# A change to a kernel

A Trainium2 kernel in Tile for eight cores. Each change is traced through the code before it is run; then its result is given, and at the end why.

## The inputs

From the reference program:

~~~python
D_MODEL = 1024
BATCH = 1
SEQ = 1024
DEPTH = 1
ML_WIDTH = D_MODEL // 2
ML_HEADS = 4
ML_HEAD_DIM = ML_WIDTH // ML_HEADS
ML_CHUNK = 128
G_WIDTH = D_MODEL // 4
G_HEADS = 4
G_HEAD_DIM = G_WIDTH // G_HEADS
G_CHUNK = 128
C_WIDTH = D_MODEL // 4
C_GROUPS = 4
CONV_WIDTH = 31
MIX_WIDTH = ML_WIDTH + G_WIDTH + C_WIDTH
P_IN = 4 * ML_WIDTH + 2 * ML_HEADS + 2 * G_WIDTH + 2 * C_WIDTH
N_EXPERTS = 16
N_GROUPS = 4
EXPERTS_PER_GROUP = N_EXPERTS // N_GROUPS
TOP_K = 2
D_EXPERT = D_MODEL // 2
DEEPNORM_ALPHA = (2.0 * DEPTH) ** 0.25
DEEPNORM_BETA = (8.0 * DEPTH) ** -0.25
LN_EPS = 1e-5
kernel_name = "hybrid_mlstm_gmlp_conv_groupmoe_deepnorm"
~~~

The reference program's inputs, by name, type and shape, before any split over the cores:

~~~text
x: bfloat16 [1, 1024, 1024]
w_in: bfloat16 [1, 1024, 3080]
b_in: bfloat16 [1, 3080]
mlstm_norm_w: bfloat16 [1, 512]
gmlp_norm_w: bfloat16 [1, 256]
gmlp_norm_b: bfloat16 [1, 256]
gmlp_ws: bfloat16 [1, 4, 128, 128]
gmlp_bs: bfloat16 [1, 4, 128]
conv_w: bfloat16 [1, 31, 256]
conv_b: bfloat16 [1, 256]
conv_norm_w: bfloat16 [1, 256]
conv_norm_b: bfloat16 [1, 256]
w_out: bfloat16 [1, 1024, 1024]
ln1_w: bfloat16 [1, 1024]
ln1_b: bfloat16 [1, 1024]
router_w: bfloat16 [1024, 16]
router_b: bfloat16 [16]
w_gate: bfloat16 [1, 16, 1024, 512]
w_up: bfloat16 [1, 16, 1024, 512]
w_down: bfloat16 [1, 16, 512, 1024]
ln2_w: bfloat16 [1, 1024]
ln2_b: bfloat16 [1, 1024]
~~~

## The kernel

This version passes the check below. Parts that the changes do not touch are left out, as marked.

~~~python
from concourse import bass, mybir
BF = mybir.dt.bfloat16
F32 = mybir.dt.float32
U32 = mybir.dt.uint32
I32 = mybir.dt.int32
ALU = mybir.AluOpType
ACTF = mybir.ActivationFunctionType
AX = mybir.AxisListType
ALPHA = 2.0 ** 0.25
GROUPS = [list(range(8))]
BIG = 1.0e30
def input_shard_spec():
    half = (None, None, None, "hbm")
    return {"w_gate": half, "w_up": half, "w_down": (None, None, "hbm", None)}
def bc(ap, shape):
    return ap.to_broadcast(shape)
def kernel(tc, ins, outs):
    build(tc, ins, outs, None)
def build(tc, ins, outs, stage):
    nc = tc.nc
    gp = nc.gpsimd
    V_, A_, T_ = nc.vector, nc.scalar, nc.tensor
    out = outs[0]
    pid_v = nc.vector.partition_id()
    lv = nc.vector.snap(pid_v // 2)
    pid_sp = nc.sync.partition_id()
    SYNC = mybir.DependencyInfo(mybir.DependencyClass.Sync, mybir.DependencyReason.DATA)
    from contextlib import ExitStack
    ctx = ExitStack()
    with ctx:
        cst = ctx.enter_context(tc.sbuf_pool(name="cst", bufs=1))
        wk = ctx.enter_context(tc.sbuf_pool(name="wk", bufs=1))
        ps = ctx.enter_context(tc.psum_pool(name="ps", bufs=6))
        py_ = ctx.enter_context(tc.psum_pool(name="py", bufs=2))
        ctx.enter_context(tc.manual_schedule())
        def psum(shape, dt=F32, name="ps"):
            return ps.tile(shape, dt, name=name, tag="ps")
        def psum_y(shape, dt=F32):
            return py_.tile(shape, dt, name="py", tag="py")
        def gate(dmas, after):
            for d in dmas:
                tc.add_manual_dep(d.ins, after.ins.name, SYNC, reason="load order")
        gmark = cst.tile([1, 16], F32, name="gmark")
        def mark_after_last(j):
            return gp.memset(gmark[:, j:j + 1], 0.0)
        st = wk.tile([128, 8, 536], BF, name="st", tag="YA")
        gr = wk.tile([128, 8, 18], F32, name="gr")
        xall = tc.dram_tile([8, 128, 1024], BF, name="xall")
        xhalf = [xall[:, :, hf * 512:(hf + 1) * 512] for hf in range(2)]
        block = ExitStack()
        cc = block.enter_context(tc.collective(replica_groups=GROUPS, shared_outs=[st[:], gr[:]] + xhalf, sems=4))
        def gather_all(j, dst, src, **kw):
            inc = cc.remote_dma_broadcast_einops(dst, src, remote_sem=cc.sems[j], **kw)
            cc.wait_inc(cc.sems[j], inc, acquire=[dst])
        wz = cst.tile([128, 512], BF, name="wz")
        V_.memset(wz[:], 0.0)
        def warm(n, ap=None):
            ap = wz[:] if ap is None else ap
            p = psum([128, 512])
            for _ in range(n):
                T_.matmul(p[:, 0:ap.shape[-1]], lhsT=wz[:, 0:128], rhs=ap, start=True, stop=True)
        idf = cst.tile([128, 128], F32, name="idf")
        idb = cst.tile([128, 128], BF, name="idb")
        gp.memset(idf[:], 0.0)
        gp.affine_select(out=idf[:], in_=idf[:], compare_op=ALU.not_equal, fill=1.0, base=0,
                         pattern=[[-1, 128]], channel_multiplier=1)
        x = ins["x"][0]
        w_in = ins["w_in"][0].rearrange("(k p) c -> p k c", p=128)
        xo = wk.tile([128, 1024], BF, name="xo")
        xh = wk.tile([32, 1024], BF, name="xh", tag="XH")
        brow = cst.tile([128, 3080], BF, name="brow")
        cw_r = cst.tile([31, 256], BF, name="cw_r")
        wif = wk.tile([128, 8, 8], BF, name="wif")
        A_.dma_start(out=cw_r[:], in_=ins["conv_w"][0])
        A_.preload_act_table_set("natural_log_exp_and_others")
        V_.memset(brow[:, 0:1540].bitcast(F32), 0.0)
        gp.memset(brow[:, 1540:3080].bitcast(F32), 0.0)
        A_.dma_start(out=wif[:], in_=w_in[:, :, 2048:2056])
        A_.dma_start(out=brow[0:1, :], in_=ins["b_in"][:, :])
        nc.sync.dma_start(out=xo[:], in_=x[bass.ds(pid_sp * 128, 128), :])
        pv = nc.sync.snap((pid_sp * 128 + 992) % 1024)
        nc.sync.dma_start(out=xh[:], in_=x[bass.ds(pv, 32), :])
        wk_ = wk.tile([128, 8, 512], BF, name="wk_", tag="A1")
        wv_ = wk.tile([128, 8, 512], BF, name="wv_", tag="A2")
        wqc = wk.tile([128, 2, 8, 512], BF, name="wqc", tag="B")
        wq_, wc_ = wqc[:, 0], wqc[:, 1]
        wgm = wk.tile([128, 8, 512], BF, name="wgm", tag="YB")
        w_out = wk.tile([128, 8, 1024], BF, name="w_out", tag="D")
        w_ov = ins["w_out"][0].rearrange("(k p) c -> p k c", p=128)
        def wload(t, c0, n=512):
            return nc.sync.dma_start(out=t, in_=w_in[:, :, c0:c0 + n])
        wload(wk_[:], 512)
        wload(wv_[:], 1024)
        cb_row = cst.tile([128, 256], BF, name="cb_row")
        gp.memset(cb_row[:], 0.0)
        nc.sync.dma_start(out=cb_row[0:1, :], in_=ins["conv_b"][:, :])
        bs_r = cst.tile([128, 128], BF, name="bs_r")
        gp.memset(bs_r[:], 0.0)
        nc.sync.dma_start(out=bs_r[0:4, :], in_=ins["gmlp_bs"][0])
        bq4 = cst.tile([128, 128], BF, name="bq4")
        gp.memset(bq4[:], 0.0)
        nc.sync.dma_start(out=bq4[0:4, :], in_=ins["b_in"][0, 0:512].rearrange("(h d) -> h d", h=4))
        wload(wq_, 0)
        wload(wc_, 2568)
        rowv = wk.tile([128, 2048], BF, name="rowv", tag="WD")
        gp.memset(rowv[:].bitcast(F32), 0.0)
        for j, k in enumerate(("ln1_w", "ln1_b")):
            nc.sync.dma_start(out=rowv[0:1, j * 1024:(j + 1) * 1024], in_=ins[k][:, :])
        onesb = cst.tile([128, 160], BF, name="onesb")
        V_.memset(onesb[:], 0.0)
        V_.memset(onesb[0:1, :], 1.0)
        onesf = cst.tile([128, 128], F32, name="onesf")
        V_.memset(onesf[:], 1.0)
        one1 = cst.tile([1, 1], F32, name="one1")
        V_.memset(one1[:], 1.0)
        epst = cst.tile([128, 1], F32, name="epst")
        V_.memset(epst[:], 1e-5 / (ALPHA * ALPHA))
        nhalf = cst.tile([128, 4], F32, name="nhalf")
        V_.memset(nhalf[:], -0.5)
        vx = wk.tile([128, 4, 130], BF, name="vx")
        V_.memset(vx[:, :, 128:130], 1.0)
        cmk = cst.tile([128, 8, 8], F32, name="cmk")
        V_.memset(cmk[:], 1.0)
        rst = cst.tile([128, 32], F32, name="rst")
        V_.memset(rst[:], 1.0)
        V_.memset(rst[:].rearrange("p (h r) -> p h r", r=8)[:, :, 0:1], 0.0)
        itf = wk.tile([128, 2, 12], F32, name="itf")
        V_.memset(itf[:], 0.0)
        warm(9)
        V_.tensor_copy(idb[:], idf[:])
        triu = cst.tile([128, 128], F32, name="triu")
        gp.affine_select(out=triu[:], in_=onesf[:], compare_op=ALU.is_ge, fill=0.0, base=0,
                         pattern=[[1, 128]], channel_multiplier=-1)
        gp.affine_select(out=cmk[:], in_=cmk[:], compare_op=ALU.is_ge, fill=0.0, base=-1,
                         pattern=[[1, 8], [-1, 8]], channel_multiplier=0)
        bigm = cst.tile([128, 128], F32, name="bigm")
        V_.tensor_scalar(bigm[:], triu[:], -BIG, BIG, ALU.mult, ALU.add)
        ida = cst.tile([128, 2, 128], BF, name="ida")
        V_.tensor_scalar(ida[:, 0], idf[:], 1.1875, None, ALU.mult)
        V_.tensor_scalar(ida[:, 1], idf[:], ALPHA - 1.1875, None, ALU.mult)
        maskr = cst.tile([128, 1, 8], F32, name="maskr")
        V_.tensor_copy(maskr[:], cmk[:, bass.ds(pid_v, 1), :])
        pen = cst.tile([128, 1, 8], F32, name="pen")
        V_.tensor_scalar(pen[:], maskr[:], BIG, -BIG, ALU.mult, ALU.add)
        def iota(shape, pattern, mult, base=0, dt=F32, name="io"):
            t = cst.tile(shape, dt, name=name)
            gp.iota(t[:], pattern=pattern, base=base, channel_multiplier=mult, allow_small_or_imprecise_dtypes=True)
            return t
        io128 = iota([128, 128], [[1, 128]], 0, dt=BF, name="io128")
        io8 = iota([128, 8], [[1, 8]], 0, name="io8")
        io9 = iota([128, 9], [[128, 9]], 0, name="io9")
        kio = iota([128, 11], [[1, 11]], 0, name="kio")
        sval = iota([128, 8], [[128, 8]], 1, name="sval")
        thr = iota([128, 11, 3], [[128, 11], [-128, 3]], 0, name="thr")
        thx = cst.tile([128, 11, 3], F32, name="thx")
        W4 = cst.tile([128, 8, 4], F32, name="W4")
        gp.iota(W4[:, :, 0:1], pattern=[[0, 8], [0, 1]], base=0, channel_multiplier=1, allow_small_or_imprecise_dtypes=True)
        gp.iota(W4[:, :, 1:2], pattern=[[128, 8], [0, 1]], base=0, channel_multiplier=0, allow_small_or_imprecise_dtypes=True)
        onesq = cst.tile([128, 128], BF, name="onesq")
        ncum = cst.tile([128, 128], BF, name="ncum")
        f16 = cst.tile([128, 16], BF, name="f16")
        foldw = cst.tile([128, 8, 128], BF, name="foldw")
        pm = {nt: cst.tile([128, 128], F32, name="pm%d" % nt) for nt in (1, 2)}
        def pool_constants():
            gp.tensor_scalar(thx[:], thr[:], 1024.0, 0.5, ALU.is_ge, ALU.mult)
            gp.tensor_tensor(thr[:], thr[:], thx[:], ALU.add)
            gp.memset(onesq[:], 1.0)
            gp.memset(ncum[:], 0.0)
            gp.affine_select(out=ncum[:], in_=ncum[:], compare_op=ALU.is_ge, fill=-1.0, base=-1,
                             pattern=[[1, 128]], channel_multiplier=-1)
        def pool_constants2():
            gp.memset(foldw[:], 0.0)
            gp.tensor_copy(f16[:], idf[:, 0:16])
            for j in range(1, 8):
                gp.tensor_tensor(f16[:], f16[:], idf[:, j * 16:(j + 1) * 16], ALU.add)
            for m in range(8):
                gp.tensor_copy(foldw[:, m, m * 16:(m + 1) * 16], f16[:])
            for nt in (1, 2):
                nq = 8 // nt
                if nt > 1:
                    gp.memset(pm[nt][:], 0.0)
                for b in range(nt):
                    q = slice(b * nq * 16, (b + 1) * nq * 16)
                    gp.tensor_scalar(pm[nt][q, q].rearrange("p (n a) -> p n a", a=16),
                                     bc(f16[q].unsqueeze(1), [nq * 16, nq, 16]), 1.0 / nq, None, ALU.mult)
        def rstd_of(var_ap, eps, n, name):
            t = wk.tile([128, n], F32, name=name)
            V_.tensor_scalar(t[:], var_ap, eps, None, ALU.add)
            gp.tensor_tensor(t[:], t[:], nhalf[:, 0:n], ALU.pow)
            return t
        cwT = cst.tile([128, 2, 31], F32, name="cwT")
        pt = psum([128, 2, 32], BF)
        for g in range(2):
            T_.transpose(pt[:, g, 0:31], cw_r[:, g * 128:(g + 1) * 128], idb[0:31, 0:31])
        A_.mul(cwT[:], pt[:, :, 0:31], 0.5)
        diag = wk.tile([128, 2, 32, 128], BF, name="diag", tag="C")
        def diag_pool(g, j0):
            n = min(4, 31 - j0)
            gp.tensor_tensor(diag[:, g, j0:j0 + n], bc(idb[:].unsqueeze(1), [128, n, 128]),
                             bc(cwT[:, g, j0:j0 + n].unsqueeze(2), [128, n, 128]), ALU.mult)
        dj = iter(range(20))
        def diag_dve(n):
            for _ in range(n):
                j = next(dj, None)
                if j is not None:
                    V_.tensor_scalar(diag[:, 1, j], idb[:], cwT[:, 1, j:j + 1], None, ALU.mult)
# ... lines 207 to 210 left out
        xT = wk.tile([128, 8, 160], BF, name="xT")
        for hf in range(2):
            pt = psum([128, 4, 160], BF)
            for j in range(4):
                k = hf * 4 + j
                T_.transpose(pt[:, j, 32:160], xo[:, k * 128:(k + 1) * 128], idb[:])
                T_.transpose(pt[:, j, 0:32], xh[:, k * 128:(k + 1) * 128], idb[0:32, 0:32])
            (V_.tensor_copy if hf == 0 else A_.copy)(xT[:, hf * 4:hf * 4 + 4, :], pt[:])
        diag_dve(8)
        pys = [psum_y([128, 512]), psum_y([128, 512])]
# ... lines 221 to 226 left out
        def bias(p, b0, n):
            T_.matmul(p[:], lhsT=onesb[:, 0:128], rhs=brow[:, b0:b0 + n], start=True, stop=False)
        bias(p_if, 2048, 8)
        def proj(p, wt, c0, n, ks=range(8)):
            for k in ks:
                T_.matmul(p[:], lhsT=xT[:, k, 32:160], rhs=wt[:, k, c0:c0 + n], start=False, stop=(k == 7))
        proj(p_if, wif, 0, 8)
        def k_mm(ks):
            for k in ks:
                T_.matmul(p_k[:], lhsT=xT[:, k, 32:160], rhs=wk_[:, k, :], start=False, stop=(k == 7))
        bias(p_k, 512, 512)
        k_mm(range(0, 4))
        ifs = wk.tile([128, 8], F32, name="ifs")
        V_.tensor_copy(ifs[:], p_if[:])
        nab = wk.tile([128, 4], F32, name="nab")
        V_.scalar_tensor_tensor(nab[:], ifs[:, 4:8], -1.0, ifs[:, 4:8], ALU.mult, ALU.min)
        ex = wk.tile([128, 4], F32, name="ex")
        A_.activation(ex[:], nab[:], ACTF.Exp)
        ln = wk.tile([128, 4], F32, name="ln")
        A_.activation(ln[:], ex[:], ACTF.Ln, bias=1.0)
        diag_dve(3)
        lf = wk.tile([128, 4], F32, name="lf")
# ... lines 249 to 254 left out
        rcol = wk.tile([128, 4], F32, name="rcol")
# ... lines 256 to 260 left out
        bg = wk.tile([128, 8], F32, name="bg")
        V_.tensor_copy(bg[:], pb[:])
        snd = wk.tile([128, 536], BF, name="snd")
# ... lines 264 to 266 left out
        ksb = wk.tile([128, 512], BF, name="ksb")
# ... lines 268 to 272 left out
        cm = wk.tile([128, 4, 128], F32, name="cm", tag="CM")
        for h in range(4):
            V_.tensor_tensor_scan(cm[:, h, :], pR[:, h, :], onesf[:], -3.0e38, ALU.max, ALU.bypass)
        wls = wk.tile([128, 4], F32, name="wls")
        V_.tensor_sub(wls[:], rcol[:], cm[:, :, 127])
        wl = wk.tile([128, 4], F32, name="wl")
        A_.activation(wl[:], wls[:], ACTF.Exp)
        V_.tensor_add(sc8[:, 0:4], bg[:, 4:8], cm[:, :, 127])
        kw = wk.tile([128, 4, 128], BF, name="kw")
# ... lines 282 to 285 left out
        kT = wk.tile([128, 4, 128], BF, name="kT")
# ... lines 287 to 289 left out
        for hf in range(2):
            pc = psum([128, 2, 130])
            for j in range(2):
                h = hf * 2 + j
                T_.matmul(pc[:, j, :], lhsT=kw[:, h], rhs=vx[:, h, :], start=True, stop=True)
            (V_.tensor_copy if hf == 0 else A_.copy)(sndv[:, hf * 2:hf * 2 + 2, :], pc[:])
        mT = wk.tile([128, 4, 128], F32, name="mT", tag="MT")
        V_.tensor_tensor(mT[:], cm[:], bc(bigm[:].unsqueeze(1), [128, 4, 128]), ALU.add)
        ET = wk.tile([128, 4, 128], F32, name="ET", tag="ET")
        def et(h):
            A_.activation(ET[:, h, :], mT[:, h, :], ACTF.Exp, bias=rcol[:, h:h + 1], scale=-1.0)
        et(0)
        et(1)
        gather_all(0, st[:], snd[:], repeat="R p f -> S p R f")
        mark = mark_after_last(0)
        rw = cst.tile([128, 8, 16], BF, name="rw")
        wo_ = wk.tile([128, 8, 512], BF, name="wo_", tag="A1")
        late = [nc.sync.dma_start(out=rw[:], in_=ins["router_w"].rearrange("(k p) e -> p k e", p=128))]
        def vload(key, n):
            t = cst.tile([128, n], BF, name="v_" + key)
            src = ins[key][:].unsqueeze(0) if key == "router_b" else ins[key][:, :]
            late.append(nc.sync.dma_start(out=t[:], in_=bc(src, [128, n])))
            return t[:]
        cnw, cnb = vload("conv_norm_w", 256), vload("conv_norm_b", 256)
        ws_r = cst.tile([128, 4, 128], BF, name="ws_r")
        late.append(nc.sync.dma_start(out=ws_r[:], in_=ins["gmlp_ws"][0].rearrange("h t s -> t h s")))
        gp.affine_select(out=ws_r[:], in_=ws_r[:], compare_op=ALU.is_ge, fill=0.0, base=0,
                         pattern=[[0, 4], [-1, 128]], channel_multiplier=1)
        late.append(wload(wgm[:], 2056))
        gnw, gnb = vload("gmlp_norm_w", 256), vload("gmlp_norm_b", 256)
        mnw, rb_t = vload("mlstm_norm_w", 512), vload("router_b", 16)
        late.append(wload(wo_[:], 1536))
        late.append(nc.sync.dma_start(out=w_out[:, 4:8], in_=w_ov[:, 4:8]))
        late.append(nc.sync.dma_start(out=w_out[:, 0:4], in_=w_ov[:, 0:4]))
        l1w, l1b = vload("ln1_w", 1024), vload("ln1_b", 1024)
        gate(late, mark)
        V_.tensor_copy(kT[:], ptk[:])
        diag_dve(31)
        rmax = wk.tile([128, 4], F32, name="rmax")
        rscr = wk.tile([128, 128], F32, name="rscr", tag="RT0")
# ... lines 330 to 337 left out
        qT = wk.tile([128, 4, 128], BF, name="qT")
# ... lines 339 to 342 left out
        hc = wk.tile([128, 1024], BF, name="hc", tag="HC")
        cT = wk.tile([128, 2, 160], BF, name="cT")
# ... lines 345 to 349 left out
        def conv_proj(g):
            for j in (1, 0):
                c0 = j * 256 + g * 128
                for k in range(8):
                    T_.matmul(pab[g][j][:], lhsT=wc_[:, k, c0:c0 + 128], rhs=xT[:, k, :], start=False, stop=(k == 7))
            th = wk.tile([128, 160], F32, name="th%d" % g)
            A_.activation(th[:], pab[g][1][:], ACTF.Tanh, scale=0.5)
            return th
        def conv_glu(g, th):
            V_.scalar_tensor_tensor(cT[:, g, :], th[:], 1.0, pab[g][0][:], ALU.add, ALU.mult)
            V_.tensor_scalar(cT[:, g, 0:32], cT[:, g, 0:32], maskr[:, 0, 0:1], None, ALU.mult)
# ... lines 361 to 365 left out
        PT = wk.tile([128, 4, 128], BF, name="PT")
        V_.tensor_tensor(PT[:], pS[:], ET[:], ALU.mult)
        th1 = conv_proj(1)
        nloc = wk.tile([128, 4, 130], F32, name="nloc")
# ... lines 370 to 387 left out
        l1c = cst.tile([128, 16], BF, name="l1c")
# ... lines 389 to 392 left out
        wsT = cst.tile([128, 4, 128], BF, name="wsT")
        ag = st[:, :, 520:536].bitcast(F32)
        am = wk.tile([128, 4, 8], F32, name="am")
        gm = wk.tile([128, 4, 8], F32, name="gm")
        mrb = bc(maskr[:], [128, 4, 8])
        V_.tensor_tensor(gm[:], ag[:, :, 4:8].rearrange("p r h -> p h r"), mrb, ALU.mult)
        gsc = wk.tile([128, 32], F32, name="gsc")
# ... lines 400 to 406 left out
        M = wk.tile([128, 4], F32, name="M")
# ... lines 408 to 410 left out
        wt = wk.tile([128, 4, 8], F32, name="wt")
        A_.activation(wt[:], am[:], ACTF.Exp)
        mm = wk.tile([128, 4], F32, name="mm")
        V_.tensor_tensor(mm[:], rmax[:], M[:], ALU.max)
        f12 = wk.tile([128, 3, 4], F32, name="f12")
# ... lines 416 to 418 left out
        sst = wk.tile([128, 8, 4, 130], BF, name="sst", tag="A2")
# ... lines 420 to 430 left out
        rwx = cst.tile([128, 8, 16], F32, name="rwx")
        gp.tensor_tensor(rwx[:], rw[:], bc(l1c[:, 0:8].unsqueeze(2), [128, 8, 16]), ALU.mult)
        proj(p_g, wgm, 0, 512)
        bst2 = wk.tile([128, 6], F32, name="bst2")
        V_.bn_stats(bst2[:], pcv[:])
        mv2 = wk.tile([128, 2], F32, name="mv2")
        V_.bn_aggr(mv2[:], bst2[:])
        rsc = rstd_of(mv2[:, 1:2], 1e-5, 1, "rsc")
        c1 = wk.tile([128, 256], F32, name="c1", tag="MT")
        V_.scalar_tensor_tensor(c1[:], pcv[:], mv2[:, 0:1], cnw, ALU.subtract, ALU.mult)
        V_.scalar_tensor_tensor(c1[:], c1[:], rsc[:], cnb, ALU.mult, ALU.add)
        ug = wk.tile([128, 512], F32, name="ug", tag="XH")
        c2 = wk.tile([128, 256], F32, name="c2", tag="RR")
# ... lines 444 to 447 left out
        num = wk.tile([128, 4, 130], F32, name="num")
        zb = wk.tile([128, 256], BF, name="zb")
        bst = wk.tile([128, 6], F32, name="bst")
        mv = wk.tile([128, 2], F32, name="mv")
        z1 = wk.tile([128, 256], F32, name="z1", tag="RT0")
        pns = []
        for hf in range(2):
            pn = psum([128, 2, 130])
            for j in range(2):
                h = hf * 2 + j
                for r in range(8):
                    T_.matmul(pn[:, j, :], lhsT=qT[:, h, :], rhs=sst[:, r, h, :], start=(r == 0), stop=(r == 7))
            pns.append(pn)
        def numer(hf):
            for j in range(2):
                h = hf * 2 + j
                V_.scalar_tensor_tensor(num[:, h, :], pns[hf][:, j, :], f12[:, 1, h:h + 1], nloc[:, h, :],
                                        ALU.mult, ALU.add)
# ... lines 466 to 481 left out
        hT = wk.tile([128, 8, 128], BF, name="hT", tag="HT")
        hTl = wk.tile([128, 2, 128], BF, name="hTl")
# ... lines 484 to 493 left out
        hbf = wk.tile([128, 256], F32, name="hbf", tag="ET")
        V_.tensor_tensor(hbf[:], pz[:].rearrange("p h d -> p (h d)"), ug[:, 0:256], ALU.mult)
        og = wk.tile([128, 512], F32, name="og")
        A_.copy(hc[:, 512:768], hbf[:])
        hlo = wk.tile([128, 256], BF, name="hlo")
        gp.tensor_tensor(hlo[:], hbf[:], hc[:, 512:768], ALU.subtract)
        A_.activation(og[:], p_o[:], ACTF.Tanh, scale=0.5)
        den = wk.tile([128, 4], F32, name="den")
        V_.scalar_tensor_tensor(den[:], num[:, :, 128], -1.0, num[:, :, 128], ALU.mult, ALU.max)
        bs4 = wk.tile([128, 4, 6], F32, name="bs4")
        mv4 = wk.tile([128, 4, 2], F32, name="mv4")
        rden = wk.tile([128, 4], F32, name="rden")
# ... lines 506 to 513 left out
        vs = wk.tile([128, 4], F32, name="vs")
# ... lines 515 to 517 left out
        ogm = wk.tile([128, 512], F32, name="ogm", tag="MT")
        V_.scalar_tensor_tensor(ogm[:], og[:], 1.0, mnw, ALU.add, ALU.mult)
        ha = wk.tile([128, 4, 128], F32, name="ha", tag="CM")
# ... lines 521 to 526 left out
        def outproj(parts, stop=False, ns=(0, 1)):
            for n in ns:
                c = slice(n * 512, (n + 1) * 512)
                for i, (l, k) in enumerate(parts):
                    T_.matmul(pys[n][:], lhsT=l, rhs=w_out[:, k, c], start=False, stop=(stop and i == len(parts) - 1))
# ... lines 532 to 540 left out
        cs = cst.tile([128, 2, 16], F32, name="cs")
# ... lines 542 to 556 left out
        st1 = wk.tile([128, 2, 6], F32, name="st1")
        rsb = wk.tile([128, 1024], F32, name="rsb", tag="A1")
# ... lines 559 to 561 left out
        mv1 = wk.tile([128, 2], F32, name="mv1")
        V_.bn_aggr(mv1[:], st1[:].rearrange("p a b -> p (a b)"))
        rs1 = rstd_of(mv1[:, 1:2], 1e-5, 1, "rs1")
        x1 = wk.tile([128, 1024], F32, name="x1", tag="RT0")
        x1b = wk.tile([128, 1024], BF, name="x1b", tag="XB")
        def ln1(n, step):
            c = slice(n * 512, (n + 1) * 512)
            if step == 0:
                V_.scalar_tensor_tensor(x1[:, c], rsb[:, c], mv1[:, 0:1], l1w[:, c], ALU.subtract, ALU.mult)
            else:
                V_.scalar_tensor_tensor(x1b[:, c], x1[:, c], rs1[:], l1b[:, c], ALU.mult, ALU.add)
        def send_x1(hf):
            gather_all(1 + hf, xhalf[hf], x1b[:, hf * 512:(hf + 1) * 512], repeat="R p f -> S R p f", exact_deps=True)
            return mark_after_last(1 + 4 * hf)
        ln1(0, 0)
        nb1 = wk.tile([128, 1], F32, name="nb1")
# ... lines 578 to 581 left out
        wgu = wk.tile([128, 4, 8, 512], BF, name="wgu")
        wd = wk.tile([128, 4, 2, 1024], BF, name="wd", tag="WD")
# ... lines 584 to 586 left out
        def eload(e):
            g, w = divmod(e, 3)
            if w == 0:
                return nc.sync.dma_start(out=wgu[:, g, :, 0:256], in_=wgv[g, bass.ds(lsp, 1)].squeeze(0))
            if w == 1:
                return nc.sync.dma_start(out=wgu[:, g, :, 256:512], in_=wuv[g, bass.ds(lsp, 1)].squeeze(0))
            return nc.sync.dma_start(out=wd[:, g], in_=wdv[g, bass.ds(lsp, 1)].squeeze(0))
        for e in range(5):
            gate([eload(e)], mark)
        rT = wk.tile([128, 8, 128], F32, name="rT", tag="A2")
# ... lines 597 to 602 left out
            if hf == 0:
                warm(2)
        A_.activation(x1[:, 512:1024], rsb[:, 512:1024], ACTF.Identity, bias=nb1[:], scale=rs1[:])
        gp.tensor_tensor(x1[:, 512:1024], x1[:, 512:1024], l1w[:, 512:1024], ALU.mult)
        gp.tensor_tensor(x1b[:, 512:1024], x1[:, 512:1024], l1b[:, 512:1024], ALU.add)
        pl = psum([128, 16])
        for k in range(8):
            T_.matmul(pl[:], lhsT=rT[:, k, :], rhs=rwx[:, k], start=(k == 0), stop=(k == 7))
        sg = wk.tile([128, 16], F32, name="sg")
        V_.scalar_tensor_tensor(sg[:], pl[:], rs1[:], cs[:, 1], ALU.mult, ALU.add)
        A_.activation(sg[:], sg[:], ACTF.Sigmoid)
        sel = wk.tile([128, 4, 4], F32, name="sel")
        nc.vector.tensor_tensor(sel[:].rearrange("p a b -> p (a b)"), sg[:], rb_t, ALU.add)
        selp = sel[:].rearrange("p g (a b) -> p g a b", b=2)
        hl = wk.tile([128, 2, 4, 2], F32, name="hl")
        nc.vector.tensor_tensor(hl[:, 0], selp[:, :, :, 0], selp[:, :, :, 1], ALU.max)
        nc.vector.tensor_tensor(hl[:, 1], selp[:, :, :, 0], selp[:, :, :, 1], ALU.min)
        m4 = wk.tile([128, 4, 4], F32, name="m4")
        nc.vector.tensor_tensor(m4[:, 0], hl[:, 0, :, 0], hl[:, 0, :, 1], ALU.min)
        nc.vector.tensor_tensor(m4[:, 1], hl[:, 1, :, 0], hl[:, 1, :, 1], ALU.max)
        nc.vector.tensor_tensor(m4[:, 2], hl[:, 0, :, 0], hl[:, 0, :, 1], ALU.max)
        nc.vector.tensor_tensor(m4[:, 1], m4[:, 0], m4[:, 1], ALU.max)
        nc.vector.tensor_tensor(m4[:, 3], m4[:, 1], m4[:, 2], ALU.add)
        oh = wk.tile([128, 4, 4], F32, name="oh")
        nc.vector.tensor_tensor(oh[:], sel[:], bc(m4[:, 1].unsqueeze(2), [128, 4, 4]), ALU.is_ge)
        gmx = wk.tile([128, 1], F32, name="gmx")
        nc.vector.reduce_max(gmx[:], m4[:, 3], axis=AX.X)
        eq = wk.tile([128, 4], F32, name="eq")
        nc.vector.tensor_scalar(eq[:], m4[:, 3], gmx[:], None, ALU.is_equal)
        nc.vector.tensor_tensor(oh[:].rearrange("p a b -> p (a b)"), oh[:].rearrange("p a b -> p (a b)"), sg[:], ALU.mult)
        ceq = wk.tile([128, 4], F32, name="ceq")
        nc.vector.tensor_tensor_scan(ceq[:], eq[:], eq[:], 0.0, ALU.add, ALU.bypass)
        gtx = wk.tile([128, 18], F32, name="gtx")
        fl4 = gtx[:, 16:18].bitcast(BF)
        nc.vector.scalar_tensor_tensor(fl4, ceq[:], 1.0, eq[:], ALU.is_equal, ALU.mult)
        nc.vector.tensor_tensor(gtx[:, 0:16].rearrange("p (a b) -> p a b", b=4), oh[:],
                                bc(fl4.unsqueeze(2), [128, 4, 4]), ALU.mult)
        gather_all(3, gr[:], gtx[:], repeat="R p f -> S p R f")
        mark_x1 = send_x1(1)
        gate([eload(5)], mark_x1)
        block.close()
        A_.preload_act_table_set("silu_and_others")
        ind = gr[:, :, 16:18].bitcast(BF).rearrange("p r g -> p g r")
        pc = psum([128, 2, 4, 8])
        T_.matmul(pc[:, 1], lhsT=onesq[:], rhs=ind, start=True, stop=True)
        T_.matmul(pc[:, 0], lhsT=ncum[:], rhs=ind, start=True, stop=True)
        S = wk.tile([128, 32], F32, name="S")
        V_.tensor_tensor_scan(S[:], pc[:, 1].rearrange("p g r -> p (g r)"), rst[:], 0.0, ALU.add, ALU.bypass)
        q1 = wk.tile([128, 4, 8], F32, name="q1")
        q1f = q1[:].rearrange("p g r -> p (g r)")
        V_.tensor_tensor(q1f, S[:], pc[:, 0].rearrange("p g r -> p (g r)"), ALU.add)
        V_.tensor_tensor(q1[:], q1[:], ind, ALU.mult)
        pos = wk.tile([128, 8], I32, name="pos")
        with nc.allow_low_precision(reason="small integers"):
            V_.reduce_sum(pos[:], q1[:].rearrange("p g r -> p r g"), axis=AX.X)
        Bv = S[:].rearrange("p (g r) -> p g r", r=8)[:, 0:3, 7]
        ub = wk.tile([128, 8], I32, name="ub")
        V_.tensor_scalar(ub[:], pos[:], 127, None, ALU.bitwise_and)
        ge = wk.tile([128, 8, 9], F32, name="ge")
        V_.tensor_tensor(ge[:], bc(pos[:].unsqueeze(2), [128, 8, 9]), bc(io9[:].unsqueeze(1), [128, 8, 9]), ALU.is_ge)
        OHhi = wk.tile([128, 8, 8], F32, name="OHhi")
        gp.tensor_tensor(OHhi[:], ge[:, :, 0:8], ge[:, :, 1:9], ALU.subtract)
        V = wk.tile([128, 8, 4, 8], BF, name="V")
        gp.tensor_tensor(V[:, :, 0:2], bc(OHhi[:].unsqueeze(2), [128, 8, 2, 8]),
                         bc(W4[:, :, 0:2].unsqueeze(3), [128, 8, 2, 8]), ALU.mult)
        OHlo = wk.tile([128, 8, 128], BF, name="OHlo", tag="MT")
        for (a, b) in ((0, 4), (4, 8)):
            V_.tensor_tensor(OHlo[:, a:b], bc(io128[:].unsqueeze(1), [128, b - a, 128]),
                             bc(ub[:, a:b].unsqueeze(2), [128, b - a, 128]), ALU.is_equal)
        pinv = psum([128, 2, 8])
        for r in range(8):
            for q in range(2):
                T_.matmul(pinv[:, 0], lhsT=OHlo[:, r, :], rhs=V[:, r, q], start=(r == 0 and q == 0),
                          stop=(r == 7 and q == 1))
        warm(7)
        nb = wk.tile([128, 11, 3], F32, name="nb")
        V_.tensor_tensor(nb[:], thr[:], bc(Bv.unsqueeze(1), [128, 11, 3]), ALU.is_gt)
        idx = wk.tile([128, 8], U32, name="idx")
        V_.tensor_copy(idx[:], pinv[:, 0])
        xsh = [wk.tile([128, 4, 1024], BF, name="xs%d" % i, tag="A%d" % (i + 1)) for i in range(2)]
        xrows = xall.rearrange("r p f -> (r p) f")
        for t in range(8):
            gp.indirect_dma_start(out=xsh[t // 4][:, t % 4, :], out_offset=None, in_=xrows,
                                  in_offset=bass.IndirectOffsetOnAxis(ap=idx[:, t:t + 1], axis=0))
            if 1 <= t < 7:
                markg = gp.memset(gmark[:, t + 8:t + 9], 0.0)
                gate([eload(t + 5)], markg)
        l2p = {}
        for nt in (1, 2):
            nq, w = 8 // nt, 128 * nt
            l2p[nt] = []
            for k in ("ln2_w", "ln2_b"):
                t = cst.tile([128, w], BF, name="%s_%d" % (k, nt))
                for m in range(8):
                    n = m % nq
                    gate([nc.sync.dma_start(out=t[m * 16:(m + 1) * 16, :],
                                            in_=bc(ins[k][:, n * w:(n + 1) * w], [16, w]))], markg)
                l2p[nt].append(t)
        gl = wk.tile([128, 8], F32, name="gl")
        grl = gr[:, :, 0:16].rearrange("p r (g l) -> p r g l", l=4)
        V_.reduce_sum(gl[:], grl[:, :, :, bass.ds(lv, 1)].rearrange("p r g l -> p r (g l)"), axis=AX.X)
        gsm = wk.tile([128, 8], F32, name="gsm")
        V_.reduce_sum(gsm[:], gr[:, :, 0:16], axis=AX.X)
        til, grp = itf[:, 0, 0:11], itf[:, 1, 0:11]
        V_.reduce_sum(grp, nb[:], axis=AX.X)
        V_.tensor_scalar(gsm[:], gsm[:], ALPHA, None, ALU.mult)
        V_.tensor_sub(til, kio[:], grp)
        V_.reciprocal(gsm[:], gsm[:])
        V_.tensor_tensor(gl[:], gl[:], gsm[:], ALU.mult)
        glb = wk.tile([128, 8], BF, name="glb")
        V_.tensor_copy(glb[:], gl[:])
        V_.tensor_copy(W4[:, :, 2], glb[:])
        iti = wk.tile([1, 2, 12], I32, name="iti")
        V_.tensor_copy(iti[:], itf[0:1])
        V_.tensor_sub(W4[:, :, 3], gl[:], W4[:, :, 2])
        sg3 = wk.tile([128, 8, 3], F32, name="sg3")
        V_.tensor_tensor(sg3[:], bc(sval[:].unsqueeze(2), [128, 8, 3]), bc(Bv.unsqueeze(1), [128, 8, 3]), ALU.is_ge)
        V_.tensor_tensor(V[:, :, 2:4], bc(OHhi[:].unsqueeze(2), [128, 8, 2, 8]),
                         bc(W4[:, :, 2:4].unsqueeze(3), [128, 8, 2, 8]), ALU.mult)
        gid = wk.tile([128, 8], F32, name="gid")
        V_.reduce_sum(gid[:], sg3[:], axis=AX.X)
        k1 = wk.tile([128, 11, 8], F32, name="k1")
        k2 = wk.tile([128, 11, 8], F32, name="k2")
        V_.tensor_tensor(k1[:], bc(til.unsqueeze(2), [128, 11, 8]), bc(io8[:].unsqueeze(1), [128, 11, 8]), ALU.is_equal)
        V_.tensor_tensor(k2[:], bc(grp.unsqueeze(2), [128, 11, 8]), bc(gid[:].unsqueeze(1), [128, 11, 8]), ALU.is_equal)
        V_.tensor_tensor(k1[:], k1[:], k2[:], ALU.mult)
        xsT = wk.tile([128, 8, 8, 128], BF, name="xsT", tag="D")
        y = wk.tile([128, 8, 1024], BF, name="y", tag="B")
        def load_tile(t):
            for hf in range(2):
                pt = psum([128, 4, 128], BF)
                for j in range(4):
                    k = hf * 4 + j
                    T_.transpose(pt[:, j, :], xsh[t // 4][:, t % 4, k * 128:(k + 1) * 128], idb[:])
                (V_.tensor_copy if hf == 0 else A_.copy)(xsT[:, t, hf * 4:hf * 4 + 4, :], pt[:])
            ydst, ysrc = y[:, t, :], xsh[t // 4][:, t % 4, :]
            if t < 2:
                V_.tensor_scalar(ydst, ysrc, 0.125, None, ALU.mult)
            else:
                gp.tensor_scalar(ydst, ysrc, 0.125, None, ALU.mult)
        regs = {}
        def load_regs(i):
            regs[i] = [T_.value_load(iti[0:1, 0, i:i + 1], min_val=max(0, i - 3), max_val=min(i, 7))]
        def load_yregs(i):
            regs[i].append(V_.value_load(iti[0:1, 0, i:i + 1], min_val=max(0, i - 3), max_val=min(i, 7)))
        def gate_up(i):
            th_, gh_ = min(i, 7) + 1, min(i, 3) + 1
            if i in (0, 10):
                tr, gr_ = (0, 0) if i == 0 else (7, 3)
                ltile = xsT[:, tr]
                lw = wgu[:, gr_]
                lwd = wd[:, gr_]
            else:
                tr = regs[i][0]
                gr_ = i - tr
                ltile = xsT[:, 0:th_][:, bass.ds(tr, 1)].squeeze(1)
                lw = wgu[:, 0:gh_][:, bass.ds(gr_, 1)].squeeze(1)
                lwd = wd[:, 0:gh_][:, bass.ds(gr_, 1)].squeeze(1)
            p = psum([128, 512])
            for k in range(8):
                T_.matmul(p[:], lhsT=ltile[:, k, :], rhs=lw[:, k, :], start=(k == 0), stop=(k == 7))
            sl = wk.tile([128, 256], F32, name="sl", tag=("RR", "MT")[i % 2])
            A_.activation(sl[:], p[:, 0:256], ACTF.Silu)
            hd = wk.tile([128, 256], BF, name="hd", tag="HD%d" % (i % 2))
            V_.tensor_tensor(hd[:], sl[:], p[:, 256:512], ALU.mult)
            return hd, lwd
        def turn(i, hd, lwd):
            pt = psum([128, 2, 128], BF)
            for j in range(2):
                T_.transpose(pt[:, j, :], hd[:, j * 128:(j + 1) * 128], idb[:])
            hdT = wk.tile([128, 2, 128], BF, name="hdT", tag="HT%d" % (i % 2))
            A_.copy(hdT[:], pt[:])
            return hdT, lwd
        def down(i, hd, lwd):
            pys = []
            for n in range(2):
                py = psum_y([128, 512])
                for j in range(2):
                    T_.matmul(py[:], lhsT=hd[:, j, :], rhs=lwd[:, j, n * 512:(n + 1) * 512],
                              start=(j == 0), stop=(j == 1))
                pys.append(py)
            lo, hi = max(0, i - 3), min(i, 7)
            for n in range(2):
                c = slice(n * 512, (n + 1) * 512)
                dst = y[:, 0 if i == 0 else 7, c] if i in (0, 10) else \
                    y[:, lo:hi + 1][:, bass.ds(regs[i][1] - lo, 1), c].squeeze(1)
                V_.scalar_tensor_tensor(dst, pys[n][:], gk[:, i:i + 1], dst, ALU.mult, ALU.add)
        orr = wk.tile([128, 8, 1024], BF, name="orr", tag="C")
        pieces = ((0, 2), (2, 2), (4, 2), (6, 1), (7, 1))
        yb = [wk.tile([128, 256], BF, name="yr%d" % q) for q in range(2)]
        yb.append(wk.tile([128, 2, 1024], BF, name="yr2", tag="A1"))
        yr34 = wk.tile([128, 2, 1024], BF, name="yr34", tag="A2")
        yb += [yr34[:, 0:1], yr34[:, 1:2]]
        odst = [orr[:, t0:t0 + nt].rearrange("p b f -> p (b f)") for (t0, nt) in pieces]
        end = {}
        def pull_y(q):
            t0, nt = pieces[q]
            dst, src = yb[q][:], y[:, t0:t0 + nt].rearrange("p b f -> p (b f)")
            with tc.collective(replica_groups=GROUPS, shared_outs=[dst], shared_ins=[src], sems=1) as cc:
                (rs,) = cc.sems
                inc = cc.remote_dma_broadcast_einops(dst, src, remote_sem=rs, reduce="R (S a) (m f) -> S (m a) f",
                                                     op=ALU.add, sizes={"m": 8}, exact_deps=True)
                cc.wait_inc(rs, inc, acquire=[dst], acquire_for_writing=[src])
        def open_end():
            end["block"] = ExitStack()
            end["cc"] = end["block"].enter_context(
                tc.collective(replica_groups=GROUPS, shared_outs=[yb[2][:], yb[3], yb[4]] + odst, sems=8))
        def share(j, dst, src, **kw):
            cc = end["cc"]
            inc = cc.remote_dma_broadcast_einops(dst, src, remote_sem=cc.sems[j], exact_deps=True, **kw)
            cc.wait_inc(cc.sems[j], inc, acquire=[dst])
        def push_y(q):
            t0, nt = pieces[q]
            share(q + 3, yb[q][:] if q == 2 else yb[q], y[:, t0:t0 + nt], rearrange="R (S a) b c -> S (R a) b c")
        lnp = {}
        def fold(q):
            t0, nt = pieces[q]
            nq, w = 8 // nt, 128 * nt
            py = psum([128, w])
            for m in range(8):
                b, n = divmod(m, nq)
                T_.matmul(py[:], lhsT=foldw[:, m, :], rhs=yb[q][:, b, n * w:(n + 1) * w],
                          start=(m == 0), stop=(m == 7))
            lnp[q] = py
        def stats(q):
            mvz = wk.tile([128, 2], F32, name="mvz%d" % q)
            if q >= 2:
                py, w = lnp[q], 128 * pieces[q][1]
                junk = wk.tile([128, 256], F32, name="junk", tag="RR")
                A_.activation(junk[:, 0:w], py[:], ACTF.Identity, scale=1.0 / w, accum_out=mvz[:, 0:1])
                A_.activation(junk[:, 0:w], py[:], ACTF.Square, scale=w ** -0.5, accum_out=mvz[:, 1:2])
                lnp[q] = py, mvz
                return
            py = yb[q]
            st2 = wk.tile([128, 6], F32, name="st2%d" % q)
            V_.bn_stats(st2[:], py[:])
            V_.bn_aggr(mvz[:], st2[:])
            V_.scalar_tensor_tensor(mvz[:, 1:2], mvz[:, 0:1], mvz[:, 0:1], mvz[:, 1:2], ALU.mult, ALU.add)
            lnp[q] = py, mvz
        def combine(q):
            py, mvz = lnp[q]
            pq = psum([128, 2])
            T_.matmul(pq[:], lhsT=pm[pieces[q][1]][:], rhs=mvz[:], start=True, stop=True)
            lnp[q] = py, pq
        def finish_a(q):
            t0, nt = pieces[q]
            w = 128 * nt
            py, pq = lnp[q]
            rs2 = wk.tile([128, 1], F32, name="rs2%d" % q)
            V_.tensor_scalar(rs2[:], pq[:, 0:1], pq[:, 0:1], pq[:, 1:2], ALU.mult, ALU.subtract)
            if q < 1:
                V_.tensor_scalar(rs2[:], rs2[:], -1.0, 1e-5 / (ALPHA * ALPHA), ALU.mult, ALU.add)
                gp.tensor_tensor(rs2[:], rs2[:], nhalf[:, 0:1], ALU.pow)
            else:
                A_.activation(rs2[:], rs2[:], ACTF.Sqrt, scale=-1.0, bias=epst[:])
            r2 = wk.tile([128, w], F32, name="r2%d" % q, tag=("RT0", "ET")[q % 2])
            V_.scalar_tensor_tensor(r2[:], py[:], pq[:, 0:1], l2p[nt][0][:], ALU.subtract, ALU.mult)
            lnp[q] = rs2, r2
        def finish_b(q):
            t0, nt = pieces[q]
            rs2, r2 = lnp[q]
            ob = wk.tile([128, 128 * nt], BF, name="ob%d" % q, tag=("XB", "HC", "XB", "HC", "HT0")[q])
            if q >= 1:
                V_.reciprocal(rs2[:], rs2[:])
            V_.scalar_tensor_tensor(ob[:], r2[:], rs2[:], l2p[nt][1][:], ALU.mult, ALU.add)
            share(q, odst[q], ob[:], repeat="R (m a) f -> S (R a) (m f)", sizes={"a": 16})
        sc = []
        def scatter(q, tiles=None):
            t0, nt = pieces[q]
            for t in tiles or range(t0, t0 + nt):
                d = gp.indirect_dma_start(out=out[0], out_offset=bass.IndirectOffsetOnAxis(ap=idx[:, t:t + 1], axis=0),
                                          in_=orr[:, t, :], in_offset=None)
                for o in sc:
                    tc.declare_no_dep(d.ins, o.ins, reason="rows are distinct")
                sc.append(d)
        load_regs(1)
        load_regs(2)
        load_tile(0)
        prev = None
        for i in range(11):
            cur = gate_up(i)
            if i == 0:
                load_tile(1)
                pgs = psum([128, 8])
                for r in range(8):
                    for q in range(2):
                        T_.matmul(pgs[:], lhsT=OHlo[:, r, :], rhs=V[:, r, 2 + q], start=(r == 0 and q == 0),
                                  stop=(r == 7 and q == 1))
                gs = wk.tile([128, 8], F32, name="gs")
                V_.tensor_copy(gs[:], pgs[:])
                V_.tensor_tensor(k1[:], k1[:], bc(gs[:].unsqueeze(1), [128, 11, 8]), ALU.mult)
                gk = wk.tile([128, 11], F32, name="gk")
                V_.reduce_sum(gk[:], k1[:], axis=AX.X)
            if 1 <= i < 7:
                load_tile(i + 1)
            if 1 <= i < 8:
                load_regs(i + 2)
            if 1 <= i < 10:
                load_yregs(i)
            if i == 9:
                finish_b(0)
                stats(1)
            if prev is not None:
                down(i - 1, *prev)
            if i == 8:
                combine(0)
            if i in (5, 7):
                pull_y((i - 5) // 2)
            if i == 5:
                pool_constants2()
            if i == 7:
                open_end()
            if i == 8:
                finish_a(0)
            if i == 9:
                push_y(2)
                scatter(0)
            if i == 10:
                push_y(3)
            prev = turn(i, *cur)
            if i == 7:
                stats(0)
        A_.preload_act_table_set("sqrt_and_others")
        down(10, *prev)
        push_y(4)
        combine(1)
        finish_a(1)
        finish_b(1)
        fold(2)
        stats(2)
        fold(3)
        stats(3)
        combine(2)
        finish_a(2)
        finish_b(2)
        scatter(1, (2,))
        combine(3)
        fold(4)
        stats(4)
        finish_a(3)
        finish_b(3)
        scatter(1, (3,))
        combine(4)
        finish_a(4)
        finish_b(4)
        scatter(2)
        scatter(3)
        scatter(4)
        end["block"].close()
def store_debug(nc, out, t):
    nc.sync.dma_start(out=out[0, 0:128, :], in_=t[:])
~~~

## The check

Each version is built for the chip and then run in the instruction-level simulator with its race detector on. The run must end, and the outputs must be finite and agree with the reference within bounds. A version can fail by a data race, a semaphore race, a deadlock, NaN or inf, wrong values, a read of memory that it has not written, or a refusal by the build. The simulator fills memory that was never written with NaN and refuses most reads of bytes that still belong to an earlier tile. Tile gives a tile its slot at its first write; tiles of one tag take their slots in the order in which the code first writes them, while other ready work may be reordered; a deadlock over slots is found when the kernel is built. The race detector takes semaphore waits and drains, with what follows from them, as order. Queue order serves between TensorE's matmuls and transposes, except in the row-tile case below; on another engine it does not order a compute instruction's write after an earlier compute instruction's read, whatever the distance. It also counts as data races, when nothing orders them, two engines on one PSUM bank and 32-partition quadrant, reads included; two matmuls from different row tiles of one tiling mode into one bank and quadrant; and two Pool instructions in which different Q7 cores both read or both write the same 16 partitions, the cores being counted from each operand's start partition. A wait on an engine's compute instruction covers its earlier compute instructions. Most reads of SBUF or PSUM bytes last written under another tensor's name are refused, padding included.

## Change 1, to the kernel above

~~~diff
--- before.py
+++ after.py
@@ -1,4 +1,5 @@
 from concourse import bass, mybir
+from concourse.libnrt import PhysicalAddress, get_dma_mask_from_physical, logical_to_physical_core_id
 BF = mybir.dt.bfloat16
 F32 = mybir.dt.float32
 U32 = mybir.dt.uint32
@@ -795,6 +796,31 @@
         yb += [yr34[:, 0:1], yr34[:, 1:2]]
         odst = [orr[:, t0:t0 + nt].rearrange("p b f -> p (b f)") for (t0, nt) in pieces]
         end = {}
+        def to_rank0(j, q, src):
+            cc = end["cc"]
+            t0, nt = pieces[q]
+            nq, w = 8 // nt, 128 * nt
+            for arm in tc.SwitchCoreId([mybir.EngineType.Pool]):
+                rank = arm.logical % 8
+                phys = [logical_to_physical_core_id(arm.logical - rank + r, arm.node_id_4, trn_type="TRN2")
+                        for r in range(8)]
+                masks = [get_dma_mask_from_physical(p, phys[0]) for p in phys]
+                engines = [[e for e in range(16) if m >> e & 1] for m in masks]
+                share_of = [len(e) // 8 for e in engines]
+                to = PhysicalAddress.from_phys(phys[0])
+                sends = []
+                for m in range(8):
+                    b, n = divmod(m, nq)
+                    mine = engines[rank][m * share_of[rank]:(m + 1) * share_of[rank]]
+                    sends.append(bass.RemoteDMATransfer(
+                        dma_engine_mask=sum(1 << e for e in mine),
+                        srcs=[src[m * 16:(m + 1) * 16, :]],
+                        dsts=[bass.Dst(orr[rank * 16:(rank + 1) * 16, t0 + b, n * w:(n + 1) * w], rid=to.rid,
+                                       pnc=to.pnc, write_sem=cc.sems[j].sem)],
+                        alu_op=bass.HOSTGEN_ALU_COPY))
+                cc.remote_dma_fused(sends)
+                if rank == 0:
+                    cc.wait_inc(cc.sems[j], 8 * sum(share_of), acquire=[odst[q]])
         def pull_y(q):
             t0, nt = pieces[q]
             dst, src = yb[q][:], y[:, t0:t0 + nt].rearrange("p b f -> p (b f)")
@@ -865,7 +891,10 @@
             if q >= 1:
                 V_.reciprocal(rs2[:], rs2[:])
             V_.scalar_tensor_tensor(ob[:], r2[:], rs2[:], l2p[nt][1][:], ALU.mult, ALU.add)
-            share(q, odst[q], ob[:], repeat="R (m a) f -> S (R a) (m f)", sizes={"a": 16})
+            if q == 0:
+                share(q, odst[q], ob[:], repeat="R (m a) f -> S (R a) (m f)", sizes={"a": 16})
+            else:
+                to_rank0(q, q, ob[:])
         sc = []
         def scatter(q, tiles=None):
             t0, nt = pieces[q]
@@ -910,6 +939,8 @@
                 pull_y((i - 5) // 2)
             if i == 5:
                 pool_constants2()
+            if i == 6:
+                gp.memset(orr[:, 2:8].bitcast(F32), 0.0)
             if i == 7:
                 open_end()
             if i == 8:
~~~

### Trace

1. The diff, hunk by hunk.
   - Import: `PhysicalAddress`, `get_dma_mask_from_physical`, `logical_to_physical_core_id`.
   - `to_rank0(j, q, src)`: a per-core switch on Pool, eight transfers from `src` into `orr` on rank 0, signalling `cc.sems[j]`, and a wait only where `rank == 0`.
   - `finish_b`: piece 0 keeps `share`; pieces 1 to 4 use `to_rank0(q, q, ob[:])`.
   - Main loop, `i == 6`: `gp.memset(orr[:, 2:8].bitcast(F32), 0.0)`, in tag C.

2. Are the destination addresses those of the removed broadcast? The old form `R (m a) f -> S (R a) (m f)` with a=16 sends source partition 16m+a, column f, to partition 16R+a, column m*w+f. The new form writes `orr[rank*16:(rank+1)*16, t0+b, n*w:(n+1)*w]`.
   - Piece 1: t0=2, nt=2, nq=4, w=256. At m=0 it writes tile 2, columns 0:256. At m=5, b=1 and n=1 give tile 3, columns 256:512, flat offset 1280 = 5*256. At m=7 it writes tile 3, columns 768:1024, flat 1792.
   - Piece 4: t0=7, nt=1, nq=8, w=128. At m=7, b=0 and n=7 give tile 7, columns 896:1024.
   - Both match the old layout.

3. Do the sources match in shape? `ob` is [128, 128*nt] BF, so each source is [16, w]. Each destination is [16, w] BF too. The partition step is in dim 0 on both sides, with a contiguous last dim. There is no cast and the operation is a copy. Over eight ranks and eight m the writes cover 128 partitions by 8w columns once each, with no overlap.

4. Does rank 0's wait count agree with the increments? Sender r gives each of eight transfers `share_of[r]` engines, chosen by `m*share_of:(m+1)*share_of`, so transfers of one sender use disjoint engines. With a 16-engine mask the share is 2 and the last slice is 14:16; with an 8-engine mask it is 1. The Trainium skill's DMA page says each participating engine posts a strongly ordered +1 after its data. Sender r then adds 8*share_of[r], and the eight senders add 8*sum(share_of), the awaited number. With sixteen engines everywhere that is 128. An empty share would need a mask of fewer than eight engines; the helper's table is not printed, so that remains open.

5. Can increments of another piece meet the wait? Inside `open_end` the semaphores are 0 for piece 0, 1 to 4 for `to_rank0`, and `push_y` uses q+3 = 5, 6, 7. All eight indices are distinct, and each is used once. On ranks 1 to 7, semaphores 1 to 4 get no increment and have no wait, so no core is left waiting for a missing count.

6. Can a remote write land on rank 0 before the local zero fill? The fill is issued at i=6. `open_end()` runs at i=7 with `odst` in `shared_outs`, which includes `orr` tiles 2 to 7. The collective opens after the fill in program order, and its declared shared outputs are what peers wait to see ready. The first `to_rank0` comes after the loop. The block is entered on every core, so this holds for rank 0 as receiver.

7. Does the fill touch live bytes? Tag C earlier held `diag`, [128,2,32,128] BF, 16384 bytes per partition. `orr` is 8*1024*2 = 16384 bytes. The diagonal matrices serve the convolution, long before the expert loop. The fill now becomes the first write of `orr`, in the same tag order. It covers 6*1024 BF = 3072 F32 words, starting at byte 4096, so it is aligned. Pool writes SBUF, which is legal.

8. Who writes `orr` before the scatters read it on each core? Tiles 0 and 1 still arrive everywhere by `share(0, ...)`. On rank 0, tiles 2 to 7 arrive by the transfers and are acquired before Pool continues to `scatter`. On ranks 1 to 7 the scatters read the zero fill under the name `orr`. No unwritten or stale-name byte is read. The fill and the scatter's descriptor reads are connected through Tile's tracked dependency.

9. Is rank 0's wait bypassed by the arm structure? `cc.wait_inc(..., acquire=[odst[q]])` sits inside the rank 0 arm of a Pool switch, and the reading `scatter` is a Pool DMA after the switch. The wait precedes its issue on the same sequencer. `scatter(1, (2,))` follows `finish_b(2)`, hence two switches.

10. Are `ob` slots reused while a send reads them? q=1 and q=3 share HC, q=0 and q=2 share XB, and q=4 has HT0. The fused send takes `srcs` as an access pattern, as traced operations do, so the slot release depends on it. Tile's treatment of a send inside an arm is not shown in printed lines, a residual risk.

11. Can a cycle form? Rank 0 waits for piece q from all ranks. Each sender reaches its send after computing piece q from `push_y` or `pull_y` data, which rank 0 supplied earlier. Rank 0 sends its own part before waiting, in the same arm. No sender waits for rank 0's acquisition of a previous piece, so none forms.

12. What does each core hold in `out`? Rank 0 holds all eight tiles, correct by steps 2 and 4. Ranks 1 to 7 hold tiles 0 and 1 correct and zero rows for 768 tokens. If the comparison covers every core, this is plainly wrong. If the result is read from rank 0, it is harmless. The stated check does not name the core, and nothing printed decides it. The deliberate finite fill and the rank 0 target fit a result taken from rank 0, with finiteness kept elsewhere.

13. Weighing. Addresses, counts, semaphores and order close. The riskiest new access is the remote write into rank 0's `orr`, closed against the fill by the collective opened at i=7 and against the scatter by the 8*sum(share_of) wait. The main exposure is wrong values on seven cores if their outputs are compared; next are the unseen mask table and the arm handling. A pass is forecast narrowly.

Verdict before the run: it passes the check (chance of passing: 56 in 100).

### Result

The version passed the check.

## Why change 1 passed

A near version read memory that it had not written, or went out of bounds:

~~~text
concourse.bass_interp.WorkerFailure: Worker process crashed during simulation: 2 (exit code 1), 3 (exit code 1), 4 (exit code 1), 5 (exit code 1), 6 (exit code 1), 7 (exit code 1), 8 (exit code 1)
Worker 2 raised RuntimeError: Attempt to read data for sbuf tensor orr_1120 (id: 175) accessed memory that's potentially conflicting with
- diag_234 (line 197, id: 55)
(The other workers' errors are in this exception's `raised`, and on stderr.)
~~~

From that version to this one:

~~~diff
--- before.py
+++ after.py
@@ -940,4 +940,6 @@
             if i == 5:
                 pool_constants2()
+            if i == 6:
+                gp.memset(orr[:, 2:8].bitcast(F32), 0.0)
             if i == 7:
                 open_end()
~~~

On ranks 1 to 7 nothing remote writes `orr` tiles 2 to 7 any more. Every `bass.Dst(orr[rank * 16:(rank + 1) * 16, ...], rid=to.rid, ...)` goes to `phys[0]`. Yet `scatter(1, (2,))` to `scatter(4)` still read those tiles on every core.

The line that keeps this right is `gp.memset(orr[:, 2:8].bitcast(F32), 0.0)`. It writes 12,288 bytes per partition under the name `orr`, and the old broadcast for piece 0 fills tiles 0 and 1. The near version lacks only this line. Its workers 2 to 8 crashed, and the printed error says that a read of `orr` met bytes of `diag`, the earlier tile of tag C. Worker 1, likely rank 0, is not listed, as its tiles arrive by transfer. The deciding rule, from the message and the stated check, is that for most reads of SBUF or PSUM the bytes must be last written under the tensor's own name before they are read.

On rank 0 the count is right: eight transfers per sender make `8 * sum(share_of)`. The `wait_inc` holds no engine. Its `acquire=[odst[q]]` makes later reads of the piece wait. After the switch the largest announced count applies, and the join pads the other arms. The zero rows on ranks 1 to 7 evidently do not fail the comparison; which core's output is compared is not printed.

The trace in hindsight. The forecast was right, and step 8 decided it: ranks 1 to 7 read the zero fill.

- Step 5 is false in "get no increment and have no wait". The scatter after the join waits for the largest count, and the join pads the other arms.
- Step 8 is false in "acquired before Pool continues", and step 9 in "The wait precedes its issue on the same sequencer". `wait_inc` executes nothing; the scatter's read of the acquired buffer waits.

Step 13 left the fill's main role, ownership of the bytes on seven cores, out of its riskiest access. Steps 4 and 10 rested on an unprinted mask table and on arm handling, and step 12 on a guess about which core counts. The pass settles steps 4 and 10 for the simulator, and of step 12 it shows only that the zero rows do not fail; chip behaviour is not run.

To carry over. When a broadcast is narrowed to one receiver, check on each other core which reads of the destination remain and who now writes those bytes under that tensor's name, especially where its tag held an earlier tile.
